# A change to a kernel

A Trainium2 kernel in raw Bass. Each change is traced through the code before it is run; then its result is given, and at the end why.

## The inputs

From the reference program:

~~~python
D_MODEL = 1024
BATCH = 1
SEQ = 512
DEPTH = 2
HEAD_DIM = 64
N_DIFF_HEADS = 8
DIFF_QK_DIM = 32
N_NA_HEADS = 8
DIFF_QK_W = N_DIFF_HEADS * 2 * DIFF_QK_DIM
DIFF_V_W = N_DIFF_HEADS * HEAD_DIM
NA_W = N_NA_HEADS * HEAD_DIM
MIX_WIDTH = DIFF_V_W + NA_W
IN_PROJ_W = 2 * DIFF_QK_W + DIFF_V_W + 3 * NA_W
GRID_W = 64
NA_WIN_H = 8
NA_WIN_W = 16
T5_BUCKETS = 32
T5_MAX_EXACT = 8
T5_MAX_DIST = 128
Q_BLOCK = 128
PEER_HEADS = 8
PEER_N_KEYS = 128
PEER_N_EXPERTS = PEER_N_KEYS * PEER_N_KEYS
PEER_KEY_DIM = 256
PEER_TOPK = 16
PEER_CHUNK = 128
LN_EPS = 1e-5
NEG_INF = -1e30
kernel_name = "hymba_diff_natten_peer_deepnorm_encoder"
_drawn_inputs = setup_inputs
def setup_inputs(seed: int = 0) -> dict:
    key = jax.random.key(seed)
    ks = jax.random.split(key, 20)
    beta = (8 * DEPTH) ** -0.25
    nrm = jax.random.normal
    x = nrm(ks[0], (BATCH, SEQ, D_MODEL), jnp.float32)
    col_scale = jnp.concatenate([jnp.ones((2 * DIFF_QK_W,), jnp.float32),
                                 jnp.full((DIFF_V_W,), beta, jnp.float32),
                                 jnp.ones((2 * NA_W,), jnp.float32),
                                 jnp.full((NA_W,), beta, jnp.float32)])
    w_in = nrm(ks[1], (DEPTH, D_MODEL, IN_PROJ_W), jnp.float32) * (D_MODEL ** -0.5) * col_scale
    w_out = nrm(ks[2], (DEPTH, MIX_WIDTH, D_MODEL), jnp.float32) * (MIX_WIDTH ** -0.5) * beta
    lam_q1 = nrm(ks[3], (DEPTH, DIFF_QK_DIM), jnp.float32) * 0.1
    lam_k1 = nrm(ks[4], (DEPTH, DIFF_QK_DIM), jnp.float32) * 0.1
    lam_q2 = nrm(ks[5], (DEPTH, DIFF_QK_DIM), jnp.float32) * 0.1
    lam_k2 = nrm(ks[6], (DEPTH, DIFF_QK_DIM), jnp.float32) * 0.1
    diff_norm_g = 1.0 + 0.02 * nrm(ks[7], (DEPTH, HEAD_DIM), jnp.float32)
    t5_bias = 0.1 * nrm(ks[8], (T5_BUCKETS, N_DIFF_HEADS), jnp.float32)
    na_rpb = 0.1 * nrm(ks[9], (DEPTH, N_NA_HEADS, 2 * NA_WIN_H - 1, 2 * NA_WIN_W - 1), jnp.float32)
    ln1_g = 1.0 + 0.02 * nrm(ks[10], (DEPTH, D_MODEL), jnp.float32)
    ln1_b = 0.02 * nrm(ks[11], (DEPTH, D_MODEL), jnp.float32)
    peer_wq = nrm(ks[12], (DEPTH, D_MODEL, PEER_HEADS * PEER_KEY_DIM), jnp.float32) * (D_MODEL ** -0.5)
    peer_keys = nrm(ks[13], (DEPTH, 2, PEER_N_KEYS, PEER_KEY_DIM // 2), jnp.float32) * ((PEER_KEY_DIM // 2) ** -0.5)
    peer_u = nrm(ks[14], (DEPTH, PEER_N_EXPERTS, D_MODEL), jnp.float32) * (D_MODEL ** -0.5)
    peer_v = nrm(ks[15], (DEPTH, PEER_N_EXPERTS, D_MODEL), jnp.float32) * beta
    ln2_g = 1.0 + 0.02 * nrm(ks[16], (DEPTH, D_MODEL), jnp.float32)
    ln2_b = 0.02 * nrm(ks[17], (DEPTH, D_MODEL), jnp.float32)
    return {"x": x, "w_in": w_in, "w_out": w_out, "lam_q1": lam_q1, "lam_k1": lam_k1,
            "lam_q2": lam_q2, "lam_k2": lam_k2, "diff_norm_g": diff_norm_g, "t5_bias": t5_bias,
            "na_rpb": na_rpb, "ln1_g": ln1_g, "ln1_b": ln1_b, "peer_wq": peer_wq,
            "peer_keys": peer_keys, "peer_u": peer_u, "peer_v": peer_v,
            "ln2_g": ln2_g, "ln2_b": ln2_b}
def setup_inputs(seed=0):
    import zlib
    import numpy as np
    out = dict(_drawn_inputs(seed))
    spreads = {}
    factors = {'na_rpb': 3.254}
    for name, (base, spread) in spreads.items():
        noise = np.random.default_rng([zlib.crc32(name.encode()), seed]).standard_normal(out[name].shape)
        drawn = base * np.exp(spread * noise) if base else spread * noise
        out[name] = __import__('jax').numpy.asarray(drawn.astype(out[name].dtype))
    for name, factor in factors.items():
        out[name] = (out[name] * factor).astype(out[name].dtype)
    return out
~~~

## The kernel

This version passes the check below. Parts that the changes do not touch are left out, as marked.

~~~python
import math
from contextlib import ExitStack
import concourse.bass as bass
from concourse import mybir
F32 = mybir.dt.float32
F32R = mybir.dt.float32r
U32 = mybir.dt.uint32
ALU = mybir.AluOpType
ACT = mybir.ActivationFunctionType
AX_X = mybir.AxisListType.X
P = 128
D = 1024
T = 512
DEPTH = 2
DC = D // P
TT = T // P
HD = 64
QK = 32
NDH = 8
NNH = 8
NH = NDH + NNH
GW = 64
# ... lines 23 to 26 left out
IN_BLOCKS = 6
PH = 8
NK = 128
TOPK = 16
# ... lines 31 to 35 left out
GONE = -3.0e38
REL = 2 * T
TBW = T + (TT - 1) * P
DRS = 2 * WIN_H - 1
RPW = 2 * GW
NBR = 2 * GR - 2
UNITS = TT * NH
EG = 2
# ... lines 44 to 50 stand in the diff
UW = P * DC * EG * P
def constants():
    import numpy as np
    rel = np.arange(REL, dtype=np.int32) - (T - 1)
    half = BUCKETS // 2
    n = np.abs(rel)
    nf = np.maximum(n, 1).astype(np.float32)
    large = MAX_EXACT + (np.log(nf / np.float32(MAX_EXACT)) / np.float32(math.log(MAX_DIST / MAX_EXACT))
# ... lines 59 to 67 left out
    lam = np.stack([li, 1.0 - li], axis=1).astype(np.float32)
    return {"c_t5": onehot, "c_mask": mask, "c_lam": lam}
def at(t, offset, ap):
    return bass.AP(t.tensor, offset, ap)
def u_group(a, l, g):
    return at(a["uT"], l * (NG * UW) + g * UW, [[DC * EG * P, P], [EG * P, DC], [1, EG * P]])
def hidden_group(scratch, g):
    return at(scratch, g * (P * EG * T), [[EG * T, P], [T, EG], [1, T]])
# ... lines 76 to 78 left out
    def sb(self, name, shape, dt=F32):
        return self.ctx.enter_context(self.nc.sbuf_tensor(name, shape, dt))
# ... lines 81 to 89 left out
class Chain:
    def __init__(self, sem, eng):
        self.sem, self.eng, self.n = sem, eng, 0
    def done(self, ins):
        self.n += 1
        ins.then_inc(self.sem, 1)
    def wait(self):
        self.eng.wait_ge(self.sem, self.n)
# ... lines 98 to 103 left out
def transpose_x(nc, x, ident, bank, xt_done):
    for n in range(2 * TT):
        tt = n // 2
        for j in range(4):
            c = 4 * (n % 2) + j
            ins = nc.tensor.transpose(bank[n][:, j * P:(j + 1) * P], x[:, tt, c * P:(c + 1) * P], ident[:, :])
        ins.then_inc(xt_done, 1)
def x_high(nc, act, bank, xh, xt_done, xh_done):
    for n in range(2 * TT):
        _, cs, ts = x_part(n)
        act.wait_ge(xt_done, n + 1)
        nc.scalar.copy(xh[:, cs, ts], bank[n][:, :].rearrange("p (c t) -> p c t", c=4)).then_inc(xh_done, 1)
def x_low(nc, dve, bank, xh, xl, xh_done, xl_done):
    for n in range(2 * TT):
        _, cs, ts = x_part(n)
        dve.wait_ge(xh_done, n + 1)
        nc.vector.tensor_tensor(xl[:, cs, ts], bank[n][:, :].rearrange("p (c t) -> p c t", c=4),
                                xh[:, cs, ts].bitcast(F32), ALU.subtract).then_inc(xl_done, 1)
def norm_stats(nc, chain, xt, st, mv, pow_in, pow_asked):
    for i in range(2):
        chain.done(nc.vector.bn_stats(st[:, i, :], xt[:, i * 512:(i + 1) * 512]))
    chain.wait()
    chain.done(nc.vector.bn_aggr(mv[:, :], st[:, :, :]))
    chain.wait()
    nc.vector.tensor_scalar(pow_in, mv[:, 1:2], EPS, None, ALU.add).then_inc(pow_asked, 1)
def norm_apply(nc, dve, chain, xt, mv, g, b, pow_out, pow_done, nth):
    dve.wait_ge(pow_done, nth)
    chain.done(nc.vector.tensor_scalar(xt, xt, mv[:, 0:1], pow_out, ALU.subtract, ALU.mult))
    chain.wait()
    chain.done(nc.vector.tensor_tensor(xt, xt, g, ALU.mult))
    chain.wait()
    chain.done(nc.vector.tensor_tensor(xt, xt, b, ALU.add))
def setup(nc, a, per, t5_scratch):
    with ExitStack() as ctx:
        m = Mem(nc, ctx)
        onehot = m.sb("t5_onehot", [BUCKETS, REL])
        table = m.sb("t5_table", [BUCKETS, NDH])
        vec = m.sb("t5_vec", [NDH, REL])
        bank = [m.bank(f"t5_bank{i}") for i in range(2)]
        s = lambda name: ctx.enter_context(nc.semaphore(name))
        zeroed, made, loaded, product, copied, stored = (
# ... lines 145 to 147 left out
        def _(sp):
            sp.dma_start(onehot[:, :], a["c_t5"]).then_inc(loaded, 16)
            sp.dma_start(table[:, :], a["t5_bias"]).then_inc(loaded, 16)
            sp.dma_start(per["mask"][:, :], a["c_mask"]).then_inc(loaded, 16)
            sp.dma_start(per["x"][:, :, :], a["x"].rearrange("o (t p) d -> p (o t) d", p=P)).then_inc(loaded, 16)
            sp.wait_ge(copied, 2)
            sp.dma_start(t5_scratch, vec[:, None, :].to_broadcast([NDH, P, REL])).then_inc(stored, 16)
            sp.wait_ge(stored, 16)
        @block.gpsimd
        def _(pool):
            nc.gpsimd.memset(per["ident"][:, :], 0.0).then_inc(zeroed, 1)
            nc.gpsimd.memset(per["mhalf"][:, :], -0.5).then_inc(made, 1)
            nc.gpsimd.iota(per["iota"][:, :], [[1, NK]], base=0, channel_multiplier=0,
                           allow_small_or_imprecise_dtypes=True).then_inc(made, 1)
            pool.wait_ge(zeroed, 1)
            nc.gpsimd.affine_select(out=per["ident"][:, :], in_=per["ident"][:, :], compare_op=ALU.not_equal,
                                    fill=1.0, base=0, pattern=[[-1, P]], channel_multiplier=1).then_inc(made, 1)
        @block.tensor
        def _(pe):
            pe.wait_ge(loaded, 64)
            for i in range(2):
                nc.tensor.matmul(bank[i][0:NDH, :], table[:, :], onehot[:, i * 512:(i + 1) * 512],
                                 start=True, stop=True).then_inc(product, 1)
        @block.vector
        def _(dve):
# ... lines 173 to 180 stand in the diff
    IN_W = IN_BLOCKS * BW
    HB = BW // 2
    HALVES = 2 * IN_BLOCKS
    with ExitStack() as ctx:
        m = Mem(nc, ctx)
        xh, xl = (m.sb(n, [P, DC, T], F32R) for n in ("xh_p", "xl_p"))
        raw = [m.sb(f"w_raw{s}", [P, DC, HB]) for s in range(2)]
        wh = [m.sb(f"w_hi{s}", [P, DC, HB], F32R) for s in range(2)]
        wl = [m.sb(f"w_lo{s}", [P, DC, HB], F32R) for s in range(2)]
        bank = [m.bank(f"p_bank{b}") for b in range(BANKS)]
        loaded = [sem(f"p_loaded{s}") for s in range(2)]
# ... lines 192 to 197 stand in the diff
            def load(j):
                src = at(a["w_in"], l * (D * IN_W) + j * HB, [[IN_W, P], [P * IN_W, DC], [1, HB]])
                if j >= 2:
                    sp.wait_ge(lo_done, j - 1)
# ... lines 202 to 207 stand in the diff
            load(3)
            sp.dma_start(tb[:, :, :], at(t5_scratch, P - 1, [[REL - 1, P], [P * REL, NDH], [1, TBW]]))\
                .then_inc(tab_in, 16)
            sp.wait_ge(rpb_copied, 16)
            for j in range(4, HALVES):
                load(j)
                for h in range(j - 4, NNH, HALVES - 4):
                    for r in range(2):
                        src = at(rpb_scratch, (h * DRS + 1 - r) * GW * RPW + GW - 1,
                                 [[RPW - 1, GW], [GW * RPW, NBR], [1, GW]])
                        sp.dma_start(nb[r * GW:(r + 1) * GW, h, :, :], src).then_inc(nb_in, 16)
            sp.wait_ge(tab_in, 16)
        @block.gpsimd
        def _(pool):
            pool.wait_ge(nb_in, 16 * 2 * NNH)
            flat = nb[:, :, :, :].rearrange("p h r c -> p (h r) c")
            nc.gpsimd.tensor_tensor(flat, flat, per["mask"][:, None, :].to_broadcast([P, NNH * NBR, GW]),
                                    ALU.add).then_inc(nb_ready, 1)
        @block.scalar
        def _(act):
            def split(j):
                act.wait_ge(loaded[j % 2], 16 * (j // 2 + 1))
                if j >= 2:
                    act.wait_ge(tile_done, 2 * (j - 1))
                nc.scalar.copy(wh[j % 2][:, :, :], raw[j % 2][:, :, :]).then_inc(hi_done, 1)
            def move_out(j):
                for r in range(2):
                    n = 2 * j + r
                    act.wait_ge(tile_done, n + 1)
                    if j // 2 in (2, 5):
                        dst = qkv[j // 2][:, 2 * r:2 * r + 2, j % 2 * HB:(j % 2 + 1) * HB]
                        src = bank[n % BANKS][:, :].rearrange("p (t f) -> p t f", t=2)
                    else:
                        dst, src = qkv[j // 2][:, j % 2 * 2 + r, :], bank[n % BANKS][:, :]
                    nc.scalar.activation(dst, src, ACT.Copy, scale=scale[j // 2]).then_inc(out_done, 1)
# ... lines 243 to 248 stand in the diff
                move_out(j)
        @block.vector
        def _(dve):
            def split(j):
# ... lines 253 to 261 stand in the diff
            transpose_x(nc, x, ident, bank, xt_done)
            pe.wait_ge(xl_done, 2 * TT)
            for j in range(HALVES):
                pe.wait_ge(lo_done, j + 1)
                h_, l_ = wh[j % 2], wl[j % 2]
                for r in range(2):
                    n = 2 * j + r
# ... lines 269 to 271 left out
                    if j // 2 in (2, 5):
                        for t in range(2):
                            ts = slice((2 * r + t) * P, (2 * r + t + 1) * P)
                            for c in range(DC):
                                ins = three_pass(nc, out[:, t * HB:(t + 1) * HB], xh[:, c, ts], xl[:, c, ts],
                                                 h_[:, c, :], l_[:, c, :], c == 0, c == DC - 1)
                    else:
                        fs = slice(r * P, (r + 1) * P)
                        for c in range(DC):
# ... lines 281 to 298 stand in the diff
        wT = [m.sb(f"probsT{i}", [P, TT, P]) for i in range(2)]
        z = [m.sb(f"rowsum{i}", [P, 2, NH]) for i in range(2)]
        rz = m.sb("rowsum_inv", [P, NH])
        cf = m.sb("map1_factor", [P, 2])
        cat = m.sb("heads_out", [P, NH, HD])
        sq = m.sb("heads_sq", [P, NDH, HD])
        ms = m.sb("heads_ms", [P, 2, NDH])
        catT = m.sb("heads_outT", [P, DC, P])
        st = m.sb("bn_st", [P, 2, 6])
        mv = m.sb("bn_mv", [P, 2])
        rs = m.sb("ln_rs", [P, 2])
        SB = 4
# ... lines 311 to 320 stand in the diff
        own = sem("a_dve")
        block = ctx.enter_context(nc.Block("attend"))
        PIECES = 14
        def is_diff(u):
            return u % NH < NDH
        def maps(u):
            return 2 if is_diff(u) else 1, u // NH * (2 * NDH + NNH) + u % NH + min(u % NH, NDH)
        def with_tails(unit, tail):
            for u in range(UNITS + 1):
                unit(u)
                if u >= NH and u % NH < PIECES and u < UNITS:
                    tail(u // NH - 1, u % NH)
            for p in range(PIECES):
# ... lines 334 to 359 stand in the diff
                    act.wait_ge(maxed, before + k + 1)
                    ins = nc.scalar.activation(s[u % PB][:, k, :], s[u % PB][:, k, :], ACT.Exp, scale=-1.0,
                                               bias=mx[u % PB][:, k:k + 1],
                                               accum_out=z[u // NH % 2][:, k, u % NH:u % NH + 1])
                ins.then_inc(expd, 1)
            def move(u):
                act.wait_ge(turned, u + 1)
# ... lines 367 to 369 left out
            def unit(u):
                if u < UNITS:
                    exps(u)
                if u >= 1:
                    move(u - 1)
            def tail(qt, piece):
                if piece in (4, 6):
                    i = (piece - 4) // 2
                    act.wait_ge(cat_turned, 2 * qt + i + 1)
                    if qt >= 1:
                        act.wait_ge(hid, 2 * qt)
                    nc.scalar.copy(catT[:, 4 * i:4 * i + 4, :].rearrange("p a b -> p (a b)"),
                                   Hb[:, :]).then_inc(cat_moved, 1)
            with_tails(unit, tail)
# ... lines 384 to 400 stand in the diff
                if u >= PB:
                    dve.wait_ge(turned, u - PB + 1)
                for k in range(n):
                    dve.wait_ge(scored, before + k + 1)
                    if is_diff(u):
                        bias = tb[:, h, (TT - 1 - qt) * P:(TT - 1 - qt) * P + T]
                    else:
                        bias = nb[:, h - NDH, GR - 2 - 2 * qt:2 * GR - 2 - 2 * qt, :].rearrange("p r c -> p (r c)")
                    nc.vector.tensor_tensor_reduce(s[u % PB][:, k, :], S[(before + k) % SB][:, :], bias, -1.0,
                                                   -GONE, ALU.add, ALU.min,
                                                   mx[u % PB][:, k:k + 1]).then_inc(maxed, 1)
            def mix(u):
# ... lines 413 to 415 left out
                zz, h = z[u // NH % 2], u % NH
                chain.done(nc.vector.reciprocal(cf[:, 0:1], zz[:, 1, h:h + 1]))
                chain.wait()
                chain.done(nc.vector.scalar_tensor_tensor(cf[:, 1:2], cf[:, 0:1], neglam, zz[:, 0, h:h + 1],
                                                          ALU.mult, ALU.mult))
                chain.wait()
                nc.vector.scalar_tensor_tensor(s[u % PB][:, 0, :], s[u % PB][:, 1, :], cf[:, 1:2],
                                               s[u % PB][:, 0, :], ALU.mult, ALU.add).then_inc(mixed, 1)
            def unit(u):
                if u < UNITS:
                    maxima(u)
                if u >= 1:
                    mix(u - 1)
            def tail(qt, piece):
                d = cat[:, 0:NDH, :]
                xt = x[:, qt, :]
                if piece == 1:
                    dve.wait_ge(expd, NH * (qt + 1))
                    chain.done(nc.vector.reciprocal(rz[:, :], z[qt % 2][:, 0, :]))
                    chain.wait()
                    dve.wait_ge(summed, NH * (qt + 1))
                    for i in range(2):
                        nc.vector.tensor_tensor(
                            cat[:, 8 * i:8 * i + 8, :], O[i][:, :].rearrange("p (h d) -> p h d", h=8),
                            rz[:, 8 * i:8 * i + 8, None].to_broadcast([P, 8, HD]), ALU.mult).then_inc(o_read, 1)
                    dve.wait_ge(o_read, 2 * (qt + 1))
                    chain.done(nc.vector.tensor_tensor(sq[:, :, :], d, d, ALU.mult))
                    chain.wait()
                    chain.done(nc.vector.tensor_reduce(ms[:, 0, :], sq[:, :, :], AX_X, ALU.add))
                    chain.wait()
                    nc.vector.tensor_scalar(ms[:, 0, :], ms[:, 0, :], 1.0 / HD, EPS, ALU.mult,
                                            ALU.add).then_inc(pow_asked, 1)
                if piece == 2:
                    dve.wait_ge(pow_done, 2 * qt + 1)
                    chain.done(nc.vector.tensor_tensor(d, d, ms[:, 1, :, None].to_broadcast([P, NDH, HD]), ALU.mult))
                    chain.wait()
                    nc.vector.tensor_tensor(d, d, gd[:, None, :].to_broadcast([P, NDH, HD]),
                                            ALU.mult).then_inc(cat_done, 1)
                if piece in (8, 10):
                    i = (piece - 8) // 2
                    dve.wait_ge(hid, 2 * qt + i + 1)
                    xs = x[:, qt, i * 512:(i + 1) * 512]
                    nc.vector.scalar_tensor_tensor(xs, xs, ALPHA, Hb[:, :], ALU.mult, ALU.add).then_inc(x_done, 1)
                if piece == 11:
                    dve.wait_ge(wo_in, 48)
                    dve.wait_ge(x_done, 2 * qt + 2)
                    norm_stats(nc, chain, xt, st, mv, rs[:, 0:1], pow_asked)
                if piece == 12:
                    norm_apply(nc, dve, chain, xt, mv, lnp[:, 0, :], lnp[:, 1, :], rs[:, 1:2], pow_done, 2 * qt + 2)
            with_tails(unit, tail)
        @block.tensor
        def _(pe):
# ... lines 468 to 487 stand in the diff
                    pe.wait_ge(mixed, NDH * (u // NH) + u % NH + 1)
                else:
                    pe.wait_ge(expd, u + 1)
                if u >= 1:
                    pe.wait_ge(moved, u)
                for k in range(TT):
                    ins = nc.tensor.transpose(Tb[:, k * P:(k + 1) * P], s[u % PB][:, 0, k * P:(k + 1) * P],
                                              ident[:, :])
                ins.then_inc(turned, 1)
            def values(u):
                h = u % NH
                pe.wait_ge(moved, u + 1)
                if h == 0 and u >= NH:
                    pe.wait_ge(o_read, 2 * (u // NH))
                v = dv if is_diff(u) else nv
                for k in range(TT):
                    ins = nc.tensor.matmul(O[h // 8][:, h % 8 * HD:(h % 8 + 1) * HD], wT[u % 2][:, k, :],
                                           v[:, k, h % 8 * HD:(h % 8 + 1) * HD], start=(k == 0), stop=(k == TT - 1))
                ins.then_inc(summed, 1)
            def unit(u):
                if u == 0:
                    scores(0)
                    scores(1)
                if u + 2 < UNITS:
                    scores(u + 2)
                if u >= 1:
                    values(u - 1)
                if u < UNITS:
                    turn(u)
            def tail(qt, piece):
                if piece in (3, 5):
                    i = (piece - 3) // 2
                    pe.wait_ge(cat_done, qt + 1)
                    if i == 0 and qt >= 1:
                        pe.wait_ge(x_done, 2 * qt)
                    if i == 1:
                        pe.wait_ge(cat_moved, 2 * qt + 1)
                    for k in range(4):
                        f = 4 * i + k
                        src = cat[:, 2 * f:2 * f + 2, :].rearrange("p h d -> p (h d)")
                        ins = nc.tensor.transpose(Hb[:, k * P:(k + 1) * P], src, ident[:, :])
                    ins.then_inc(cat_turned, 1)
                if piece in (7, 9):
                    i = (piece - 7) // 2
                    if qt == 0:
                        pe.wait_ge(wo_in, 48)
                    if i == 0:
                        pe.wait_ge(cat_moved, 2 * qt + 2)
                    else:
                        pe.wait_ge(x_done, 2 * qt + 1)
                    for c in range(DC):
                        ins = nc.tensor.matmul(Hb[:, :], catT[:, c, :], wo[:, c, i * 512:(i + 1) * 512],
                                               start=(c == 0), stop=(c == DC - 1))
                    ins.then_inc(hid, 1)
            with_tails(unit, tail)
def route(nc, l, a, per, xh, xl, picks, hidden_scratch, sem):
    x, ident, iota = per["x"], per["ident"], per["iota"]
    WQ_W = PH * 2 * P
    BATCHES = PH // 2
    SETS = 4 * TT
    HB = 2 * TT
    BLOCKS = PH + NR
    TILES = 2 * PH
    with ExitStack() as ctx:
# ... lines 552 to 576 left out
        e_asked, e_done, own, picked = sem("r_e_asked"), sem("r_e"), sem("r_dve"), sem("r_picked")
# ... lines 578 to 580 left out
        def _(sp):
            def load(n):
                if n < PH:
                    src = at(a["peer_wq"], l * (D * WQ_W) + n * 2 * P, [[WQ_W, P], [P * WQ_W, DC], [1, 2 * P]])
                else:
                    src = u_group(a, l, n - PH)
                if n >= 2:
                    sp.wait_ge(lo_done, n - 1)
                sp.dma_start(raw[n % 2][:, :, :], src).then_inc(loaded[n % 2], 16)
# ... lines 590 to 601 left out
            for s in range(2):
                sp.wait_ge(hid_out[s], 16 * ((NR + 1 - s) // 2))
        @block.scalar
        def _(act):
            def split(n):
                act.wait_ge(loaded[n % 2], 16 * (n // 2 + 1))
                if n >= 2:
                    act.wait_ge(t_done, 2 * (n - 1))
                nc.scalar.copy(wh[n % 2][:, :, :], raw[n % 2][:, :, :]).then_inc(hi_done, 1)
# ... lines 611 to 621 left out
            def move_s(n):
                act.wait_ge(s_done, n + 1)
                dst = sc[n // 4][:, :, :].rearrange("p (t f) k -> p t f k", f=4)[:, :, n % 4, :]
                nc.scalar.copy(dst, bank[4 + n % 4][:, :].rearrange("p (t k) -> p t k", t=TT)).then_inc(s_moved, 1)
# ... lines 626 to 636 left out
            for tt in range(TT):
                act.wait_ge(turned, tt + 1)
                for i in range(3):
                    ins = nc.scalar.copy(picks[i][:, tt * P:(tt + 1) * P], bank[4 + tt][:, i * P:(i + 1) * P])
                ins.then_inc(moved, 1)
        @block.vector
        def _(dve):
            chain = Chain(own, dve)
            def split(n):
                if n >= BLOCKS:
                    return
                dve.wait_ge(hi_done, n + 1)
                nc.vector.tensor_tensor(wl[n % 2][:, :, :], raw[n % 2][:, :, :],
                                        wh[n % 2][:, :, :].bitcast(F32), ALU.subtract).then_inc(lo_done, 1)
# ... lines 651 to 666 left out
            def topk(j):
# ... lines 668 to 672 left out
                halves = v[:, :, :].rearrange("p (b f) k -> p b f k", f=2)
# ... lines 674 to 688 left out
                for f in range(2):
# ... lines 690 to 696 left out
                    dst = pick[f][:, :, 2 * TOPK * j:2 * TOPK * (j + 1)].rearrange("p t (h k) -> p t h k", h=2)
# ... lines 698 to 717 left out
            for j in range(BATCHES):
                dst = pick[2][:, :, 2 * TOPK * j:2 * TOPK * (j + 1)].rearrange("p t (h k) -> p t h k", h=2)
# ... lines 720 to 724 left out
        def _(pe):
# ... lines 726 to 728 left out
            def product(n):
# ... lines 730 to 735 left out
                for c in range(DC):
                    ins = three_pass(nc, bank[n % 4][:, :], wh[j % 2][:, c, fs], wl[j % 2][:, c, fs],
                                     xh[:, c, :], xl[:, c, :], c == 0, c == DC - 1)
                ins.then_inc(t_done, 1)
            def scores(n):
# ... lines 741 to 743 left out
                for tt in range(TT):
                    ins = nc.tensor.matmul(bank[4 + n % 4][:, tt * P:(tt + 1) * P], qT[n % 2][:, tt * P:(tt + 1) * P],
# ... lines 746 to 752 left out
            for tt in range(TT):
                for i in range(3):
                    ins = nc.tensor.transpose(bank[4 + tt][:, i * P:(i + 1) * P], pick[i][:, tt, :], ident[:, :])
                ins.then_inc(turned, 1)
def gates(nc, l, a, per, xh, xl, picks, gate_scratch, hidden_scratch, sem):
# ... lines 758 to 761 left out
    TPS = 2
    ST = TPS * GU * GT
    CHUNKS = EG * DC // GU
    with ExitStack() as ctx:
        m = Mem(nc, ctx)
        A = [m.sb(f"onehot1_{i}", [P, GT, NK]) for i in range(2)]
# ... lines 768 to 786 left out
        def _(sp):
# ... lines 788 to 839 left out
        def _(pe):
            def body(i, first, last):
                for k in range(TPI):
                    for u in range(GU):
# ... lines 844 to 846 left out
                        for t in range(GT):
                            ins = nc.tensor.matmul(bank[u % 4][:, t * NK:(t + 1) * NK], A[u % 2][:, t, :],
# ... lines 849 to 856 left out
                        for c in range(u * CHUNKS % DC, u * CHUNKS % DC + CHUNKS):
                            ins = three_pass(nc, hb[e][:, :], u_hi[k % 2][:, c, es], u_lo[k % 2][:, c, es],
# ... lines 859 to 863 left out
        def _(act):
# ... lines 865 to 874 left out
            def body(i, first, last):
                for k in range(TPI):
# ... lines 877 to 880 left out
                    for u in range(GU):
                        act.wait_ge(g_done, i * (TPI * GU) + (k * GU + u + 1))
                        dst = stage[k // TPS][:, :, (k % TPS * GU + u) * GT:(k % TPS * GU + u + 1) * GT]
# ... lines 884 to 889 left out
def experts(nc, l, a, per, xh, xl, gate_scratch, hidden_scratch, sem):
    x = per["x"]
    ST = T // STAGES
    with ExitStack() as ctx:
# ... lines 894 to 907 left out
        rs = [m.sb(f"ln_rs2_{t}", [P, 2]) for t in range(TT)]
        OB = 4
# ... lines 910 to 920 left out
        out_done, added, own = sem("e_out"), sem("e_added"), sem("e_dve")
        pow_asked, pow_done, scaled = sem("e_pow_asked"), sem("e_pow"), sem("e_scaled")
# ... lines 923 to 927 left out
        def _(sp):
# ... lines 929 to 968 left out
        def _(act):
# ... lines 970 to 985 left out
            def split_w(i, k, first=False, hidden=False):
                if not first:
                    act.wait_ge(out_done, i * (2 * OUTS) + OUTS * (k - 1))
                for e in range(EG):
                    act.wait_ge(gated, i * (2 * EG) + (EG * k + e + 1))
                    src = h_raw[k][:, e, :] if hidden else hg[e][:, :]
# ... lines 992 to 1015 left out
        def _(dve):
            chain = Chain(own, dve)
            def split_u(i, k):
                dve.wait_ge(u_split, i * 2 + (k + 1))
                nc.vector.tensor_tensor(u_lo[k][:, :, :], u_raw[k][:, :, :], u_hi[k][:, :, :].bitcast(F32),
                                        ALU.subtract).then_inc(u_ready, 1)
            def split_v(i, k):
                dve.wait_ge(v_split, i * 2 + (k + 1))
                nc.vector.tensor_tensor(v_lo[k][:, :, :], v_raw[k][:, :, :], v_hi[k][:, :, :].bitcast(F32),
                                        ALU.subtract).then_inc(v_ready, 1)
            def weigh(i, k, hidden=False):
# ... lines 1027 to 1029 left out
                src = [h_raw[k][:, e, :] if hidden else hg[e][:, :] for e in range(EG)]
                for e in range(EG):
# ... lines 1032 to 1034 left out
                    nc.vector.tensor_tensor(by_stage, by_stage, g_raw[k][:, :, e, :], ALU.mult).then_inc(gated, 1)
                for e in range(EG):
                    dve.wait_ge(w_split, i * (2 * EG) + (EG * k + e + 1))
                    nc.vector.tensor_tensor(w_lo[k][e][:, :], src[e], w_hi[k][e][:, :].bitcast(F32),
                                            ALU.subtract).then_inc(w_ready, 1)
# ... lines 1040 to 1042 left out
            def add_pair(i):
                for o in range(OUTS):
                    dve.wait_ge(out_done, i * (2 * OUTS) + (OUTS + o + 1))
                    xs = x[:, o // 2, o % 2 * 512:(o % 2 + 1) * 512]
                    nc.vector.tensor_tensor(xs, xs, ob[o][:, :], ALU.add).then_inc(added, 1)
            def add(i, k):
                for o in range(OUTS):
                    dve.wait_ge(out_done, i * (2 * OUTS) + (OUTS * k + o + 1))
                    xs = x[:, o // 2, o % 2 * 512:(o % 2 + 1) * 512]
                    nc.vector.tensor_tensor(xs, xs, ob[o % OB][:, :], ALU.add).then_inc(added, 1)
            for tt in range(TT):
                nc.vector.tensor_scalar(x[:, tt, :], x[:, tt, :], ALPHA, None, ALU.mult).then_inc(added, 1)
# ... lines 1055 to 1076 left out
            dve.wait_ge(added, TT + OUTS * (NF + PAIRS))
# ... lines 1078 to 1086 left out
        def _(pool):
            for tt in range(TT):
                pool.wait_ge(pow_asked, tt + 1)
                nc.gpsimd.tensor_tensor(rs[tt][:, 1:2], rs[tt][:, 0:1], per["mhalf"][:, 0:1],
                                        ALU.pow).then_inc(pow_done, 1)
        @block.tensor
        def _(pe):
            def hidden(i, k, first=False):
                pe.wait_ge(u_ready, i * 2 + (k + 1))
                for e in range(EG):
# ... lines 1097 to 1099 left out
                    for c in range(DC):
                        ins = three_pass(nc, hb[e][:, :], u_hi[k][:, c, es], u_lo[k][:, c, es],
                                         xh[:, c, :], xl[:, c, :], c == 0, c == DC - 1)
                    ins.then_inc(hid_done, 1)
            def outputs(i, k):
                pe.wait_ge(v_ready, i * 2 + (k + 1))
                pe.wait_ge(w_ready, i * (2 * EG) + EG * (k + 1))
                for o in range(OUTS):
                    pe.wait_ge(added, i * (2 * OUTS) + (OUTS * k + o + 1 + TT - OB))
                    ts, ds = slice(o // 2 * P, (o // 2 + 1) * P), slice(o % 2 * 512, (o % 2 + 1) * 512)
                    for e in range(EG):
                        ins = three_pass(nc, ob[o % OB][:, :], w_hi[k][e][:, ts], w_lo[k][e][:, ts],
                                         v_hi[k][:, e, ds], v_lo[k][:, e, ds], e == 0, e == EG - 1)
                    ins.then_inc(out_done, 1)
# ... lines 1114 to 1118 left out
            def outputs_pair(i, k, o_free):
                pe.wait_ge(v_ready, i * 2 + (k + 1))
                pe.wait_ge(w_ready, i * (2 * EG) + EG * (k + 1))
                for o in range(OUTS):
                    if k == 0:
                        o_free(o)
                    ts, ds = slice(o // 2 * P, (o // 2 + 1) * P), slice(o % 2 * 512, (o % 2 + 1) * 512)
                    for e in range(EG):
                        ins = three_pass(nc, ob[o][:, :], w_hi[k][e][:, ts], w_lo[k][e][:, ts],
                                         v_hi[k][:, e, ds], v_lo[k][:, e, ds],
                                         k == 0 and e == 0, k == 1 and e == EG - 1)
                    ins.then_inc(out_done, 1)
# ... lines 1131 to 1133 left out
            def first_free(o):
                if o < OB:
                    pe.wait_ge(added, TT + OUTS * NF - OB + o + 1)
            for k in range(2):
                outputs_pair(NF // 2, k, first_free)
            with pe.Fori(1, PAIRS) as j:
                for k in range(2):
                    outputs_pair(j + NF // 2, k,
                                 lambda o: pe.wait_ge(added, j * OUTS + (TT + OUTS * (NF - 1) + o + 1)))
def build(nc, a, out):
    t5_scratch = nc.dram_tensor("t5_vectors", [NDH, P, REL], F32).ap()
    rpb_scratch = nc.dram_tensor("rpb_rows", [NNH * DRS, GW, RPW], F32).ap()
    gate_scratch = nc.dram_tensor("gates_T", [STAGES, P, NK, T // STAGES], F32).ap()
    hidden_scratch = nc.dram_tensor("hidden_T", [NS, P, EG, T], F32).ap()
    with ExitStack() as ctx:
        m = Mem(nc, ctx)
        sem = Sems(nc, ctx)
        per = {
            "x": m.sb("x_sb", [P, TT, D]),
            "ident": m.sb("ident", [P, P]),
            "iota": m.sb("iota", [P, NK]),
            "mask": m.sb("win_mask", [P, GW]),
            "mhalf": m.sb("minus_half", [P, NDH]),
        }
        written = ctx.enter_context(nc.semaphore("written"))
        setup(nc, a, per, t5_scratch)
        with nc.Fori(0, DEPTH) as l:
            with ExitStack() as mix:
# ... lines 1162 to 1169 stand in the diff
                picks = [fm.sb(n, [P, T]) for n in ("key1T", "key2T", "gateT")]
                route(nc, l, a, per, xh, xl, picks, hidden_scratch, sem)
                gates(nc, l, a, per, xh, xl, picks, gate_scratch, hidden_scratch, sem)
                experts(nc, l, a, per, xh, xl, gate_scratch, hidden_scratch, sem)
            nc.gpsimd.sem_clear(range(min(sem.nums), max(sem.nums) + 1))
            nc.all_engine_barrier(sem_only=True)
        block = ctx.enter_context(nc.Block("store"))
        @block.sync
        def _(sp):
            sp.dma_start(out.rearrange("o (t p) d -> p (o t) d", p=P), per["x"][:, :, :]).then_inc(written, 16)
            sp.wait_ge(written, 16)
_NAMES = ["x", "w_in", "w_out", "lam_q1", "lam_k1", "lam_q2", "lam_k2", "diff_norm_g", "t5_bias", "ln1_g", "ln1_b",
          "peer_wq", "peer_v", "ln2_g", "ln2_b"]
def kernel(**inputs):
# ... lines 1184 to 1194 left out
    maps, aps = {}, {}
    for n, v in arrays.items():
        maps[f"in_{n}"] = v
        aps[n] = nc.dram_tensor(f"in_{n}", v.shape, mybir.dt.from_np(v.dtype), kind="ExternalInput").ap()
    out = nc.dram_tensor("out", (1, T, D), F32, kind="ExternalOutput").ap()
    build(nc, aps, out)
    r = run_bass_kernel_spmd(nc, [maps], core_ids=[0])
    return r.results[0]["out"]
~~~

## The check

Each version is built for the chip and then run in the instruction-level simulator with its race detector on. The run must end, and the outputs must be finite and agree with the reference within bounds. A version can fail by a data race, a semaphore race, a deadlock, NaN or inf, wrong values, a read of memory that it has not written, or a refusal by the build. The simulator fills memory that was never written with NaN and refuses most reads of bytes that still belong to an earlier tile. The race detector takes semaphore waits and drains, with what follows from them, as order. Queue order serves between TensorE's matmuls and transposes, except in the row-tile case below; on another engine it does not order a compute instruction's write after an earlier compute instruction's read, whatever the distance. It also counts as data races, when nothing orders them, two engines on one PSUM bank and 32-partition quadrant, reads included; two matmuls from different row tiles of one tiling mode into one bank and quadrant; and two Pool instructions in which different Q7 cores both read or both write the same 16 partitions, the cores being counted from each operand's start partition. A wait on an engine's compute instruction covers its earlier compute instructions. Most reads of SBUF or PSUM bytes last written under another tensor's name are refused, padding included.

## Change 1, to the kernel above

~~~diff
--- before.py
+++ after.py
@@ -44,7 +44,7 @@
 NG = NK // EG
 GT = 4
 GU = 8
-NR = 10
+NR = 12
 NGH = T // (GT * GU)
 STAGES = 8
 NS = NR + NGH
@@ -173,8 +173,9 @@
             for i in range(2):
                 dve.wait_ge(product, i + 1)
                 nc.vector.tensor_copy(vec[:, i * 512:(i + 1) * 512], bank[i][0:NDH, :]).then_inc(copied, 1)
-def project(nc, l, a, per, qkv, tables, sem, t5_scratch, rpb_scratch):
+def project(nc, l, a, per, qkv, tables, lam, sem, t5_scratch, rpb_scratch):
     x, ident = per["x"], per["ident"]
+    lqk, lcon, gd, ls = lam
     tb, nb = tables
     scale = [QK ** -0.5, 1.0, 1.0, HD ** -0.5, 1.0, 1.0]
     BANKS = 8
@@ -192,6 +193,7 @@
         hi_done, lo_done, tile_done, out_done = sem("p_hi"), sem("p_lo"), sem("p_tile"), sem("p_out")
         xt_done, xh_done, xl_done = sem("p_xt"), sem("p_xh"), sem("p_xl")
         rpb_copied, tab_in, nb_in, nb_ready = sem("p_rpb"), sem("p_tab"), sem("p_nb"), sem("p_nb_ready")
+        par_in, lam_a, lam_b, own = sem("p_par"), sem("p_lam_dots"), sem("p_lam_exp"), sem("p_dve")
         block = ctx.enter_context(nc.Block("project"))
         @block.sync
         def _(sp):
@@ -202,6 +204,10 @@
                 sp.dma_start(raw[j % 2][:, :, :], src).then_inc(loaded[j % 2], 16)
             load(0)
             load(1)
+            for i, n in enumerate(("lam_q1", "lam_k1", "lam_q2", "lam_k2")):
+                sp.dma_start(lqk[:, i, :], at(a[n], l * QK, [[0, P], [1, QK]])).then_inc(par_in, 16)
+            sp.dma_start(lcon[:, :], at(a["c_lam"], l * 2, [[0, P], [1, 2]])).then_inc(par_in, 16)
+            sp.dma_start(gd[:, :], at(a["diff_norm_g"], l * HD, [[0, P], [1, HD]])).then_inc(par_in, 16)
             sp.dma_start(rpb_scratch, at(a["na_rpb"], l * (NNH * DRS * RPW), [[RPW, NNH * DRS], [0, GW], [1, RPW]]))\
                 .then_inc(rpb_copied, 16)
             load(2)
@@ -243,6 +249,8 @@
             split(0)
             x_high(nc, act, bank, xh, xt_done, xh_done)
             split(1)
+            act.wait_ge(lam_a, 1)
+            nc.scalar.activation(ls[:, 2:4], ls[:, 0:2], ACT.Exp).then_inc(lam_b, 1)
             for j in range(HALVES):
                 if j + 1 < HALVES and j >= 1:
                     split(j + 1)
@@ -253,9 +261,23 @@
                 dve.wait_ge(hi_done, j + 1)
                 nc.vector.tensor_tensor(wl[j % 2][:, :, :], raw[j % 2][:, :, :],
                                         wh[j % 2][:, :, :].bitcast(F32), ALU.subtract).then_inc(lo_done, 1)
+            chain = Chain(own, dve)
             split(0)
             x_low(nc, dve, bank, xh, xl, xh_done, xl_done)
-            for j in range(1, HALVES):
+            split(1)
+            dve.wait_ge(par_in, 16 * 6)
+            for i in range(2):
+                ins = nc.vector.tensor_tensor_reduce(lqk[:, 2 * i, :], lqk[:, 2 * i, :], lqk[:, 2 * i + 1, :], 1.0,
+                                                     0.0, ALU.mult, ALU.add, ls[:, i:i + 1])
+            ins.then_inc(lam_a, 1)
+            nc.vector.tensor_scalar(gd[:, :], gd[:, :], lcon[:, 1:2], None, ALU.mult)
+            for j in range(2, 4):
+                split(j)
+            dve.wait_ge(lam_b, 1)
+            chain.done(nc.vector.tensor_tensor(ls[:, 4:5], ls[:, 3:4], ls[:, 2:3], ALU.subtract))
+            chain.wait()
+            nc.vector.tensor_tensor(ls[:, 5:6], ls[:, 4:5], lcon[:, 0:1], ALU.subtract)
+            for j in range(4, HALVES):
                 split(j)
         @block.tensor
         def _(pe):
@@ -281,18 +303,18 @@
                             ins = three_pass(nc, out[:, :], h_[:, c, fs], l_[:, c, fs], xh[:, c, :], xl[:, c, :],
                                              c == 0, c == DC - 1)
                     ins.then_inc(tile_done, 1)
-def attend(nc, l, a, per, qkv, tables, sem):
+def attend(nc, l, a, per, qkv, tables, lam, sem):
     x, ident = per["x"], per["ident"]
     tb, nb = tables
     dqT, dkT, dv, nqT, nkT, nv = qkv
+    _, _, gd, ls = lam
+    neglam = ls[:, 5:6]
     with ExitStack() as ctx:
         m = Mem(nc, ctx)
         wo = m.sb("w_out_sb", [P, DC, D])
         lnp = m.sb("ln1_params", [P, 2, D])
-        lqk = m.sb("lam_qk", [P, 4, QK])
-        lcon = m.sb("lam_con", [P, 2])
-        gd = m.sb("diff_g", [P, HD])
-        ls = m.sb("lam_work", [P, 8])
+        qd = m.sb("q_diff_rows", [P, 4, 4, P])
+        qn = m.sb("q_na_rows", [P, 4, 2, P])
         PB = 3
         s = [m.sb(f"probs{i}", [P, 2, T]) for i in range(PB)]
         mx = [m.sb(f"rowmax{i}", [P, 2]) for i in range(PB)]
@@ -311,10 +333,9 @@
         S = [m.bank(f"S{i}") for i in range(SB)]
         Tb, Hb = m.bank("Tb"), m.bank("Hb")
         O = [m.bank(f"O{i}") for i in range(2)]
-        par_in, wo_in = sem("a_par"), sem("a_wo")
+        wo_in, cleared, placed = sem("a_wo"), sem("a_cleared"), sem("a_placed")
         scored, maxed, expd, mixed = sem("a_scored"), sem("a_maxed"), sem("a_expd"), sem("a_mixed")
         turned, moved, summed = sem("a_turned"), sem("a_moved"), sem("a_summed")
-        lam_a, lam_b = sem("a_lam_dots"), sem("a_lam_exp")
         pow_asked, pow_done = sem("a_pow_asked"), sem("a_pow_done")
         o_read, cat_done, cat_turned, cat_moved, hid, x_done = (
             sem("a_o_read"), sem("a_cat"), sem("a_cat_turned"), sem("a_cat_moved"), sem("a_hid"), sem("a_x"))
@@ -334,26 +355,38 @@
                 tail(TT - 1, p)
         @block.sync
         def _(sp):
-            for i, n in enumerate(("lam_q1", "lam_k1", "lam_q2", "lam_k2")):
-                sp.dma_start(lqk[:, i, :], at(a[n], l * QK, [[0, P], [1, QK]])).then_inc(par_in, 16)
-            sp.dma_start(lcon[:, :], at(a["c_lam"], l * 2, [[0, P], [1, 2]])).then_inc(par_in, 16)
-            sp.dma_start(gd[:, :], at(a["diff_norm_g"], l * HD, [[0, P], [1, HD]])).then_inc(par_in, 16)
             sp.dma_start(wo[:, :, :], at(a["w_out"], l * (D * D), [[D, P], [P * D, DC], [1, D]])).then_inc(wo_in, 16)
             sp.dma_start(lnp[:, 0, :], at(a["ln1_g"], l * D, [[0, P], [1, D]])).then_inc(wo_in, 16)
             sp.dma_start(lnp[:, 1, :], at(a["ln1_b"], l * D, [[0, P], [1, D]])).then_inc(wo_in, 16)
         @block.gpsimd
         def _(pool):
-            for qt in range(TT):
-                pool.wait_ge(pow_asked, 2 * qt + 1)
-                nc.gpsimd.tensor_tensor(ms[:, 1, :], ms[:, 0, :], per["mhalf"][:, 0:NDH],
-                                        ALU.pow).then_inc(pow_done, 1)
-                pool.wait_ge(pow_asked, 2 * qt + 2)
-                nc.gpsimd.tensor_tensor(rs[:, 1:2], rs[:, 0:1], per["mhalf"][:, 0:1],
-                                        ALU.pow).then_inc(pow_done, 1)
+            def place(qt, g):
+                n, src, dst = (4, dqT, qd) if g < 4 else (2, nqT, qn)
+                for r in range(n):
+                    rows = slice(r * P // n, (r + 1) * P // n)
+                    ins = nc.gpsimd.tensor_copy(dst[rows, g % 4, r, :], src[rows, g % 4, qt * P:(qt + 1) * P])
+                ins.then_inc(placed, 1)
+            def unit(u):
+                if u % 2 == 1 and u + NH < UNITS:
+                    n, before = maps(u)
+                    pool.wait_ge(scored, before + n)
+                    place(u // NH + 1, u % NH // 2)
+            def tail(qt, piece):
+                if piece == 1:
+                    pool.wait_ge(pow_asked, 2 * qt + 1)
+                    nc.gpsimd.tensor_tensor(ms[:, 1, :], ms[:, 0, :], per["mhalf"][:, 0:NDH],
+                                            ALU.pow).then_inc(pow_done, 1)
+                if piece == 11:
+                    pool.wait_ge(pow_asked, 2 * qt + 2)
+                    nc.gpsimd.tensor_tensor(rs[:, 1:2], rs[:, 0:1], per["mhalf"][:, 0:1],
+                                            ALU.pow).then_inc(pow_done, 1)
+            nc.gpsimd.memset(qn[:, :, :, :], 0.0).then_inc(cleared, 1)
+            pool.wait_ge(cleared, 2)
+            for g in range(NH // 2):
+                place(0, g)
+            with_tails(unit, tail)
         @block.scalar
         def _(act):
-            act.wait_ge(lam_a, 1)
-            nc.scalar.activation(ls[:, 2:4], ls[:, 0:2], ACT.Exp).then_inc(lam_b, 1)
             def exps(u):
                 n, before = maps(u)
                 for k in range(n):
@@ -384,17 +417,7 @@
         @block.vector
         def _(dve):
             chain = Chain(own, dve)
-            dve.wait_ge(par_in, 16 * 6)
-            for i in range(2):
-                ins = nc.vector.tensor_tensor_reduce(lqk[:, 2 * i, :], lqk[:, 2 * i, :], lqk[:, 2 * i + 1, :], 1.0,
-                                                     0.0, ALU.mult, ALU.add, ls[:, i:i + 1])
-            ins.then_inc(lam_a, 1)
-            chain.done(nc.vector.tensor_scalar(gd[:, :], gd[:, :], lcon[:, 1:2], None, ALU.mult))
-            dve.wait_ge(lam_b, 1)
-            chain.done(nc.vector.tensor_tensor(ls[:, 4:5], ls[:, 3:4], ls[:, 2:3], ALU.subtract))
-            chain.wait()
-            neglam = ls[:, 5:6]
-            chain.done(nc.vector.tensor_tensor(neglam, ls[:, 4:5], lcon[:, 0:1], ALU.subtract))
+            nc.vector.memset(qd[:, :, :, :], 0.0).then_inc(cleared, 1)
             def maxima(u):
                 qt, h = u // NH, u % NH
                 n, before = maps(u)
@@ -468,20 +491,17 @@
             def scores(u):
                 qt, h = u // NH, u % NH
                 n, before = maps(u)
-                qs = slice(qt * P, (qt + 1) * P)
+                if u % 2 == 0 or u < 2:
+                    pe.wait_ge(placed, u // 2 + 1)
                 for k in range(n):
                     if before + k >= SB:
                         pe.wait_ge(maxed, before + k - SB + 1)
                     out = S[(before + k) % SB]
                     if is_diff(u):
-                        r = slice(h % 2 * HD + k * QK, h % 2 * HD + (k + 1) * QK)
-                        ins = nc.tensor.matmul(out[:, :], dqT[r, h // 2, qs], dkT[r, h // 2, :],
-                                               start=True, stop=True, tile_position=(r.start, 0))
+                        q, key = qd[:, h // 2, h % 2 * 2 + k, :], dkT[:, h // 2, :]
                     else:
-                        g = h - NDH
-                        r = slice(g % 2 * HD, (g % 2 + 1) * HD)
-                        ins = nc.tensor.matmul(out[:, :], nqT[r, g // 2, qs], nkT[r, g // 2, :],
-                                               start=True, stop=True)
+                        q, key = qn[:, (h - NDH) // 2, h % 2, :], nkT[:, (h - NDH) // 2, :]
+                    ins = nc.tensor.matmul(out[:, :], q, key, start=True, stop=True)
                     ins.then_inc(scored, 1)
             def turn(u):
                 if is_diff(u):
@@ -1162,8 +1182,10 @@
                 mm = Mem(nc, mix)
                 qkv = [mm.sb(n, [P, 4, 512]) for n in ("dqT", "dkT", "dv", "nqT", "nkT", "nv")]
                 tables = mm.sb("t5_toeplitz", [P, NDH, TBW]), mm.sb("na_toeplitz", [P, NNH, NBR, GW])
-                project(nc, l, a, per, qkv, tables, sem, t5_scratch, rpb_scratch)
-                attend(nc, l, a, per, qkv, tables, sem)
+                lam = (mm.sb("lam_qk", [P, 4, QK]), mm.sb("lam_con", [P, 2]), mm.sb("diff_g", [P, HD]),
+                       mm.sb("lam_work", [P, 8]))
+                project(nc, l, a, per, qkv, tables, lam, sem, t5_scratch, rpb_scratch)
+                attend(nc, l, a, per, qkv, tables, lam, sem)
             with ExitStack() as ffn:
                 fm = Mem(nc, ffn)
                 xh, xl = (fm.sb(n, [P, DC, T], F32R) for n in ("x1_hi", "x1_lo"))
~~~

### Trace

1. Hunks in order.
- `NR` 10 to 12: changes `NS`, `BLOCKS`, the `hidden_scratch` shape and the `hid_out` counts.
- `project` takes `lam` = `lqk, lcon, gd, ls`; new semaphores `par_in, lam_a, lam_b, own`.
- `project` SP: six parameter DMAs on `par_in`.
- `project` ACT: waits `lam_a`, Exp into `ls[:, 2:4]`, increments `lam_b`.
- `project` DVE: the lambda arithmetic sits between the splits; the `gd` scaling and the `ls[:, 5:6]` write carry no increment.
- `attend`: reads `gd`, `neglam` from `lam`; new `qd [P,4,4,P]`, `qn [P,4,2,P]`; semaphores `cleared`, `placed`.
- `attend` Pool: memset `qn`, `place` copies, pow moved under `with_tails`.
- `attend` ACT/DVE: lambda code removed with its `par_in`, `lam_a`, `lam_b` waits; DVE memsets `qd`.
- `attend` PE: `scores` waits `placed`, full 128-row matmuls into `S`.
- `build`: `lam` allocated in the `mix` scope.

2. Lambda code in `project`. Six DMAs give 96 and `dve.wait_ge(par_in, 16 * 6)` waits for the full count. The two reduces write `ls[:, 0]` and `ls[:, 1]`; the increment on the second covers the first. ACT waits `lam_a`, DVE waits `lam_b`, then `chain.wait()` orders `ls[:, 4:5]` before its reader. Does the new ACT wait close a cycle? ACT runs `split(0)`, `x_high`, `split(1)`, then waits `lam_a`. DVE needs `hi_done >= 2` and `xh_done`, both issued earlier on ACT, then increments `lam_a`. DVE `split(2)` and `split(3)` need `hi_done` 3 and 4. ACT `split(2)` needs `tile_done >= 2`, which needs `lo_done >= 1`; ACT `split(3)` needs `tile_done >= 4`, which needs `lo_done >= 2`. Both are given before the lambda code on DVE. SP issues the parameter DMAs before any wait. No cycle forms.

3. Readers of `gd` and `neglam` in `attend`. The two writes have no increment of their own, but DVE `split(4..11)` follow them and increment `lo_done`; PE waits `lo_done >= 12`, and a wait on an engine's compute instruction covers its earlier compute instructions. PE's `tile_done` then orders ACT's `move_out`. In `attend`, `mix` reads `neglam` after maxima that wait `scored`, from the same PE queue after that wait, and `gd` is read later still. The order follows through `lo_done` and `scored`. `lam` lives in the `mix` scope, so the names stay the same in both blocks.

4. First writes to `qd`, `qn`. `cleared` gets one increment from DVE and one from Pool; `pool.wait_ge(cleared, 2)` needs both. The whole tensors are zeroed under their own names before any copy, so PE reads no unwritten byte. The ordering of these memsets against earlier tenants of the bytes lies at the block boundary, which the printed lines do not show.

5. Values. For `qd`, slot `r` holds rows `32r..32r+31` of `dqT[:, g, qs]` and zeros elsewhere. The old rows started at `h % 2 * 64 + k * 32`, which is slot `h % 2 * 2 + k`; the new index matches. For `qn`, `g % 4` with g = 4..7 gives 0..3 = `(h - NDH) // 2`, and slot `h % 2` holds 64 rows. The zero rows multiply finite `dkT`/`nkT` data, so the scores are unchanged. All score matmuls now use the full array, so no row-tile pair remains.

6. Counts on `placed`. The first eight `place(0, g)` give 1..8. `unit(u)` for odd u with `u + 16 < 64` places `(u // 16 + 1, u % 16 // 2)`: u=1 gives count 9 = (1,0); u=15 gives 16 = (1,7); u=47 gives 32 = (3,7). PE at even u waits `u // 2 + 1`: u=16 needs 9, u=30 needs 16, u=62 needs 32. u=1 needs 1. Each matches the group read, and odd units share the group of the even unit before them.

7. Overwrite after PE reads. u=1: `maps` gives n=2, before=2, so `scored >= 4`, which covers the four matmuls of heads 0 and 1. u=9: n=1, before=9+8=17, wait 18, covering heads 8 and 9. u=17: before=24+1+1=26, wait 28. The write into group g follows the last matmul that reads it.

8. Deadlock through Pool's order. Tail piece 1 of tile 0 comes after `unit(17)`: Pool waits `scored >= 28`, then `pow_asked >= 1`. DVE reaches that ask after `maxima(17)`, `mix(16)` and `summed >= 16`. PE gives `values(15)` in `unit(16)` after `scores(18)`, which needs `placed >= 10`, given at Pool `unit(3)`. PE's `placed` needs lag Pool by about 14 units: `scores(32)` needs count 17 from Pool `unit(17)`, before the pow. Piece 11 follows `unit(27)`; PE up to `unit(27)` needs only `placed <= 15`. The waits all resolve.

9. Neighbours on Pool inside `place`. The check counts as a race two Pool instructions in which different Q7 cores both read or both write the same 16 partitions, cores counted from each operand's start partition. Within one `place`, the copies start at 0, 32, 64, 96 and cover disjoint partitions, so they do not collide. Across consecutive calls: `place(0,3)` ends with r=3, writing `qd[96:128]` and reading `dqT[96:128]`; counted from start 96, partitions 96-111 belong to core 0. `place(0,4)` follows with no wait: r=1 writes `qn[64:128]` and reads `nqT[64:128]`; counted from 64, partitions 96-111 belong to core 2. Likewise `qd[32:64]` (core 0 on 32-47) against `qn[0:64]` (core 2 on 32-47). The loop `for g in range(NH // 2): place(0, g)` has no `pool.wait_ge(placed, ...)` between calls. The Trainium skill, GPSIMD Engine Reference, states that consecutive Pool instructions are no barrier between Q7 cores. The rule is worded by partitions, not by bytes, so the different tensors do not close it. Nothing orders the pair: `cleared` precedes both, and the `placed` increments are waited on by PE only.

10. Later pairs of the same kind. The pow at piece 1 writes `ms[:, 1, :]` from partition 0, so partitions 32-47 fall to core 2; `place(2,0)` just before writes `qd[32:64]` on core 0. `pow_asked >= 1` follows from PE having waited `placed` only up to about 10, not 17, so this pair is unordered too. The memset of `qn` is closed off by `cleared`.

11. `NR = 12`. Most of the lines that use `NR` and `NS` in `route`, `gates` and `experts`, with those that set `NF` and `PAIRS`, are left out; the printed `hid_out` count gives 96 and 96.

12. Space. `qd` adds 4·4·128·4 = 8192 bytes and `qn` 4096 per partition. `lam` adds 512+8+256+32 = 808 bytes to `project`. The totals cannot be formed because constants are left out. The partition-sliced Pool copies start at quadrant boundaries, touch SBUF only and are fp32 on both sides.

13. Weighing. Counts, values and deadlock close in steps 2 to 8. The open fault is step 9: Pool copies with start partitions 32 and 0, or 96 and 64, put different cores on the same 16 partitions with no wait between them, on every schedule, at the start of the first `attend`. Step 10 repeats it later. The doubt is whether the detector also demands overlapping bytes, in which case these pairs are clean and the version would pass. The forecast is a data race between `place(0, g < 4)` and `place(0, 4)`.

Verdict before the run: it fails with a data race (chance of passing: 42 in 100).

### Result

The version failed with a data race.

~~~text
RaceCondition: Serialization hazard (Pool instruction with Q7 core 0 reading SBUF partitions 32-47 then Pool instruction with Q7 core 2 reading SBUF partitions 32-47): the earlier instruction is Pool instruction #25 and engine Pool is only synchronized with Pool instructions through #11 when the current instruction issues; two Q7 cores both reading, or both writing, the same 16 SBUF partitions at the same time can corrupt data and hang the Pool engine (seen on trn2 hardware). Make the Pool engine wait for the earlier instruction's completion before it issues the current one.
Earlier instruction:
I-1257 :  PL TensorCopy out=[dt.float32@q_diff_rows_set+67200:[[2048, 32], [1, 128]]] in=[dt.float32@dqT_set+67072:[[2048, 32], [1, 128]]] 
Current instruction:
I-1260 :  PL TensorCopy out=[dt.float32@q_na_rows_set:[[1024, 64], [1, 128]]] in=[dt.float32@nqT_set:[[2048, 64], [1, 128]]] 
~~~

## Trying a fix

Step 9 found this fault. Pool instruction #25 is `place(0, 3)` with r=1, and the current one is `place(0, 4)` with r=0: cores 0 and 2 on partitions 32-47. #11 is the `qn` memset behind `cleared`. Step 10's copy-to-pow pairs need the same wait, as do the pow-to-copy pairs.

~~~diff
--- before.py
+++ after.py
@@ -367,4 +367,5 @@
                     ins = nc.gpsimd.tensor_copy(dst[rows, g % 4, r, :], src[rows, g % 4, qt * P:(qt + 1) * P])
                 ins.then_inc(placed, 1)
+                pool.wait_ge(placed, NH // 2 * qt + g + 1)
             def unit(u):
                 if u % 2 == 1 and u + NH < UNITS:
@@ -377,8 +378,10 @@
                     nc.gpsimd.tensor_tensor(ms[:, 1, :], ms[:, 0, :], per["mhalf"][:, 0:NDH],
                                             ALU.pow).then_inc(pow_done, 1)
+                    pool.wait_ge(pow_done, 2 * qt + 1)
                 if piece == 11:
                     pool.wait_ge(pow_asked, 2 * qt + 2)
                     nc.gpsimd.tensor_tensor(rs[:, 1:2], rs[:, 0:1], per["mhalf"][:, 0:1],
                                             ALU.pow).then_inc(pow_done, 1)
+                    pool.wait_ge(pow_done, 2 * qt + 2)
             nc.gpsimd.memset(qn[:, :, :, :], 0.0).then_inc(cleared, 1)
             pool.wait_ge(cleared, 2)
~~~

Each `place` now ends with Pool waiting for its own count, `8 * qt + g + 1`, which runs 1 to 32, and each pow waits for its own `pow_done`, 1 to 8. No change of core mapping stays unordered. The waits name instructions already issued, so they add no cycle and no space. The remaining risk is a later fault that this early one hid, chiefly in the left-out lines that use `NR = 12`. Chance of passing: 85 in 100.

The patched version passed the check.

The run confirms that the patched version passes the whole check; it was not run on a chip. The patch cures the fault, with more order than needed: waits between copies of one slicing, such as after `place(0, 0)`, and after the last pows separate no change of cores. It gives up the overlap of Q7 cores there. The pow waits were not tested alone. The forecast's worry about left-out `NR` lines was a guess that did not come true.

## Why change 1 failed

The deciding rule comes from the check and the message: cores are counted from each operand's start partition, and two of them that both read or both write the same 16 partitions need an order, even where the tensors differ.

Before the change, the printed Pool instructions of `attend` were only the pows, all starting at partition 0, so each 16 partitions kept one core. The line `rows = slice(r * P // n, (r + 1) * P // n)` ended that.

The message reports corruption and Pool hangs seen on trn2; this version was not run on a chip.

The trace in hindsight. Step 9 decided it. The result settles step 13's doubt: overlapping bytes are not required.

Step 8 holds: `summed >= 16` comes after `scores(18)`, which needs `placed >= 10`, and `mix(16)` and `maxima(17)` need at most count 9, so 10 is the largest need. Step 10's "about 10" is exactly 10 by the same chain, while `place(2, 0)` gives count 17.

No run reported step 10's pow pair, since the first fault ended the failing run. The patched version orders it by the wait on `placed` after `place(2, 0)`. Steps 11 and 12 rested on left-out lines and said so.

To carry over. When a change adds Pool instructions on partition slices, count the Q7 cores from each operand's start partition and compare with neighbouring Pool instructions, even on other tensors. Different cores that both read or both write the same 16 partitions need, between them, a Pool wait that covers the completion of the earlier instruction or an explicit Pool drain, or operands that all start at the same partition. A wait that merely stands between them, such as the one on `pow_asked`, does not serve.
